# Early load of one expert weight block into the idle query/key area, with the expert activations moved and the slot counts adjusted in a two-layer attention and MoE kernel

A Trainium2 kernel in raw Bass, reviewed for correctness before it was run.

## The reference

~~~python
import math
import jax, jax.numpy as jnp
from jax import lax
import numpy as np
D_MODEL = 1024
BATCH = 1
SEQ = 256
DEPTH = 2
N_MIXERS = 3
Q_BLOCK = 128
ROPE_THETA = 10000.0
EPS = 1e-6
MAX_POS_OFFSET = 1024
SB_HEADS = 16
SB_HEAD_DIM = D_MODEL // SB_HEADS
MLA_HEADS = 16
MLA_Q_RANK = 384
MLA_KV_RANK = 256
MLA_NOPE = 64
MLA_ROPE = 32
MLA_V = 64
DIFF_HEADS = 8
DIFF_HEAD_DIM = D_MODEL // (2 * DIFF_HEADS)
N_GROUPS = 4
EXPERTS_PER_GROUP = 4
N_EXPERTS = N_GROUPS * EXPERTS_PER_GROUP
EXPERT_TOPK = 2
EXPERT_FF = 512
kernel_name = 'hybrid_sb_mla_diff_hmoe_adaln'
def rmsnorm(x, g):
    xf = x.astype(jnp.float32)
    y = xf * lax.rsqrt(jnp.mean(xf * xf, axis=-1, keepdims=True) + EPS)
    return (y * g.astype(jnp.float32)).astype(x.dtype)
def rope_tables(positions, dim):
    inv_freq = ROPE_THETA ** (-jnp.arange(0, dim, 2, dtype=jnp.float32) / dim)
    ang = positions.astype(jnp.float32)[..., None] * inv_freq
    return jnp.cos(ang), jnp.sin(ang)
def apply_rope(t, cos, sin):
    c = cos[:, None].astype(t.dtype)
    s = sin[:, None].astype(t.dtype)
    t1, t2 = jnp.split(t, 2, axis=-1)
    return jnp.concatenate([t1 * c - t2 * s, t2 * c + t1 * s], axis=-1)
def split_heads(t, n):
    b, s, _ = t.shape
    return t.reshape(b, s, n, -1).transpose(0, 2, 1, 3)
def merge_heads(t):
    b, h, s, d = t.shape
    return t.transpose(0, 2, 1, 3).reshape(b, s, h * d)
def block_mask(start, seq, strict):
    q_pos = start + jnp.arange(Q_BLOCK, dtype=jnp.int32)
    k_pos = jnp.arange(seq, dtype=jnp.int32)
    if strict:
        return k_pos[None, :] < q_pos[:, None]
    return k_pos[None, :] <= q_pos[:, None]
def sweep_query_blocks(fn, qs):
    b, _, s, _ = qs[0].shape
    nb = s // Q_BLOCK
    blocks = tuple(q.reshape(q.shape[0], q.shape[1], nb, Q_BLOCK, q.shape[3]).transpose(2, 0, 1, 3, 4) for q in qs)
    starts = jnp.arange(nb, dtype=jnp.int32) * Q_BLOCK
    out = lax.map(lambda a: fn(a[0], *a[1]), (starts, blocks))
    return out.transpose(1, 2, 0, 3, 4).reshape(b, out.shape[2], s, out.shape[-1])
def stick_breaking_attention(h, w_qkv, w_o):
    q, k, v = jnp.split(h @ w_qkv, 3, axis=-1)
    q, k, v = (split_heads(t, SB_HEADS) for t in (q, k, v))
    seq = k.shape[2]
    scale = SB_HEAD_DIM ** -0.5
    def blk(start, qb):
        z = jnp.einsum('bhqd,bhkd->bhqk', qb, k).astype(jnp.float32) * scale
        mask = block_mask(start, seq, True)
        log_beta = jax.nn.log_sigmoid(z)
        log_one_minus = jnp.where(mask, jax.nn.log_sigmoid(-z), 0.0)
        log_stick = lax.cumsum(log_one_minus, axis=3, reverse=True) - log_one_minus
        a = jnp.where(mask, jnp.exp(log_beta + log_stick), 0.0)
        return jnp.einsum('bhqk,bhkd->bhqd', a.astype(v.dtype), v)
    return merge_heads(sweep_query_blocks(blk, (q,))) @ w_o
def latent_attention(h, cos, sin, w_in, g_q, g_kv, w_q_up, w_kv_up, w_o):
    lat = h @ w_in
    c_q = rmsnorm(lat[..., :MLA_Q_RANK], g_q)
    c_kv = rmsnorm(lat[..., MLA_Q_RANK:MLA_Q_RANK + MLA_KV_RANK], g_kv)
    k_rope = apply_rope(lat[:, None, :, MLA_Q_RANK + MLA_KV_RANK:], cos, sin)[:, 0]
    q = split_heads(c_q @ w_q_up, MLA_HEADS)
    q_nope = q[..., :MLA_NOPE]
    q_rope = apply_rope(q[..., MLA_NOPE:], cos, sin)
    kv = split_heads(c_kv @ w_kv_up, MLA_HEADS)
    k_nope, v = kv[..., :MLA_NOPE], kv[..., MLA_NOPE:]
    seq = k_nope.shape[2]
    scale = (MLA_NOPE + MLA_ROPE) ** -0.5
    def blk(start, qn, qr):
        s = (jnp.einsum('bhqd,bhkd->bhqk', qn, k_nope)
             + jnp.einsum('bhqr,bkr->bhqk', qr, k_rope)).astype(jnp.float32) * scale
        s = jnp.where(block_mask(start, seq, False), s, -jnp.inf)
        p = jax.nn.softmax(s, axis=-1)
        return jnp.einsum('bhqk,bhkd->bhqd', p.astype(v.dtype), v)
    return merge_heads(sweep_query_blocks(blk, (q_nope, q_rope))) @ w_o
def differential_attention(h, cos, sin, w_qkv, lam_q1, lam_k1, lam_q2, lam_k2, g_sub, w_o, lambda_init):
    q, k, v = jnp.split(h @ w_qkv, 3, axis=-1)
    q = apply_rope(split_heads(q, 2 * DIFF_HEADS), cos, sin)
    k = apply_rope(split_heads(k, 2 * DIFF_HEADS), cos, sin)
    v = split_heads(v, DIFF_HEADS)
    f32 = jnp.float32
    lam = (jnp.exp(jnp.sum(lam_q1.astype(f32) * lam_k1.astype(f32)))
           - jnp.exp(jnp.sum(lam_q2.astype(f32) * lam_k2.astype(f32))) + lambda_init)
    b, seq = k.shape[0], k.shape[2]
    scale = DIFF_HEAD_DIM ** -0.5
    def blk(start, qb):
        s = jnp.einsum('bhqd,bhkd->bhqk', qb, k).astype(f32) * scale
        s = jnp.where(block_mask(start, seq, False), s, -jnp.inf)
        p = jax.nn.softmax(s, axis=-1).reshape(b, DIFF_HEADS, 2, Q_BLOCK, seq)
        a = p[:, :, 0] - lam * p[:, :, 1]
        return jnp.einsum('bhqk,bhkd->bhqd', a.astype(v.dtype), v)
    o = sweep_query_blocks(blk, (q,))
    o = rmsnorm(o, g_sub) * (1.0 - lambda_init)
    return merge_heads(o) @ w_o
def hierarchical_moe(h, w_group, b_group, w_router, b_router, w_gate_up, w_down):
    f32 = jnp.float32
    g_logits = (h @ w_group).astype(f32) + b_group.astype(f32)
    g_prob = jax.nn.softmax(g_logits, axis=-1)
    g_w, g_idx = lax.top_k(g_prob, 1)
    e_logits = ((h @ w_router).astype(f32) + b_router.astype(f32)).reshape(
        h.shape[0], h.shape[1], N_GROUPS, EXPERTS_PER_GROUP)
    g_onehot = jax.nn.one_hot(g_idx[..., 0], N_GROUPS, dtype=f32)
    e_in_group = jnp.sum(e_logits * g_onehot[..., None], axis=-2)
    top_logit, top_local = lax.top_k(e_in_group, EXPERT_TOPK)
    top_w = jax.nn.softmax(top_logit, axis=-1) * g_w
    expert_id = g_idx * EXPERTS_PER_GROUP + top_local
    gates = jnp.sum(jax.nn.one_hot(expert_id, N_EXPERTS, dtype=f32) * top_w[..., None], axis=-2)
    out = jnp.zeros_like(h)
    for e in range(N_EXPERTS):
        gt, up = jnp.split(h @ w_gate_up[e], 2, axis=-1)
        out = out + gates[..., e:e + 1].astype(h.dtype) * ((jax.nn.silu(gt) * up) @ w_down[e])
    return out
def diff_lambda_init(layer):
    return 0.8 - 0.6 * math.exp(-0.3 * layer)
def setup_inputs(seed: int = 0) -> dict:
    key = jax.random.key(seed)
    ks = iter(jax.random.split(key, 40))
    def nrm(shape, scale):
        return jax.random.normal(next(ks), shape, jnp.float32) * scale
    D = D_MODEL
    n_sb = len(range(0, DEPTH, N_MIXERS))
    n_mla = len(range(1, DEPTH, N_MIXERS))
    n_diff = len(range(2, DEPTH, N_MIXERS))
    x = nrm((BATCH, SEQ, D), 1.0)
    c = nrm((BATCH, D), 1.0)
    positions = jnp.arange(SEQ, dtype=jnp.int32)[None, :] + jax.random.randint(
        next(ks), (BATCH, 1), 0, MAX_POS_OFFSET, dtype=jnp.int32)
    gate_offset = jnp.zeros((6 * D,), jnp.float32).at[2 * D:3 * D].set(1.0).at[5 * D:].set(1.0)
    lat_w = MLA_Q_RANK + MLA_KV_RANK + MLA_ROPE
    return {
        'x': x,
        'c': c,
        'positions': positions,
        'norm_mix_g': 1.0 + nrm((DEPTH, D), 0.1),
        'norm_ffn_g': 1.0 + nrm((DEPTH, D), 0.1),
        'ada_w': nrm((DEPTH, D, 6 * D), 0.1 * D ** -0.5),
        'ada_b': nrm((DEPTH, 6 * D), 0.02) + gate_offset,
        'sb_w_qkv': nrm((n_sb, D, 3 * D), D ** -0.5),
        'sb_w_o': nrm((n_sb, D, D), D ** -0.5),
        'mla_w_in': nrm((n_mla, D, lat_w), D ** -0.5),
        'mla_g_q': 1.0 + nrm((n_mla, MLA_Q_RANK), 0.1),
        'mla_g_kv': 1.0 + nrm((n_mla, MLA_KV_RANK), 0.1),
        'mla_w_q_up': nrm((n_mla, MLA_Q_RANK, MLA_HEADS * (MLA_NOPE + MLA_ROPE)), MLA_Q_RANK ** -0.5),
        'mla_w_kv_up': nrm((n_mla, MLA_KV_RANK, MLA_HEADS * (MLA_NOPE + MLA_V)), MLA_KV_RANK ** -0.5),
        'mla_w_o': nrm((n_mla, MLA_HEADS * MLA_V, D), (MLA_HEADS * MLA_V) ** -0.5),
        'diff_w_qkv': nrm((n_diff, D, 3 * D), D ** -0.5),
        'diff_lam_q1': nrm((n_diff, DIFF_HEAD_DIM), 0.1),
        'diff_lam_k1': nrm((n_diff, DIFF_HEAD_DIM), 0.1),
        'diff_lam_q2': nrm((n_diff, DIFF_HEAD_DIM), 0.1),
        'diff_lam_k2': nrm((n_diff, DIFF_HEAD_DIM), 0.1),
        'diff_g_sub': 1.0 + nrm((n_diff, 2 * DIFF_HEAD_DIM), 0.1),
        'diff_w_o': nrm((n_diff, D, D), D ** -0.5),
        'moe_w_group': nrm((DEPTH, D, N_GROUPS), D ** -0.5),
        'moe_b_group': nrm((DEPTH, N_GROUPS), 0.01),
        'moe_w_router': nrm((DEPTH, D, N_EXPERTS), D ** -0.5),
        'moe_b_router': nrm((DEPTH, N_EXPERTS), 0.01),
        'moe_w_gate_up': nrm((DEPTH, N_EXPERTS, D, 2 * EXPERT_FF), D ** -0.5),
        'moe_w_down': nrm((DEPTH, N_EXPERTS, EXPERT_FF, D), EXPERT_FF ** -0.5),
        'final_g': 1.0 + nrm((D,), 0.1),
    }
def reference(x, c, positions, norm_mix_g, norm_ffn_g, ada_w, ada_b,
              sb_w_qkv, sb_w_o,
              mla_w_in, mla_g_q, mla_g_kv, mla_w_q_up, mla_w_kv_up, mla_w_o,
              diff_w_qkv, diff_lam_q1, diff_lam_k1, diff_lam_q2, diff_lam_k2, diff_g_sub, diff_w_o,
              moe_w_group, moe_b_group, moe_w_router, moe_b_router, moe_w_gate_up, moe_w_down,
              final_g):
    cos_mla, sin_mla = rope_tables(positions, MLA_ROPE)
    cos_diff, sin_diff = rope_tables(positions, DIFF_HEAD_DIM)
    c_act = jax.nn.silu(c)
    for i in range(DEPTH):
        mod = (c_act @ ada_w[i] + ada_b[i])[:, None, :]
        sh_m, sc_m, gt_m, sh_f, sc_f, gt_f = jnp.split(mod, 6, axis=-1)
        h = rmsnorm(x, norm_mix_g[i]) * (1.0 + sc_m) + sh_m
        kind, j = i % N_MIXERS, i // N_MIXERS
        if kind == 0:
            y = stick_breaking_attention(h, sb_w_qkv[j], sb_w_o[j])
        elif kind == 1:
            y = latent_attention(h, cos_mla, sin_mla, mla_w_in[j], mla_g_q[j], mla_g_kv[j],
                                 mla_w_q_up[j], mla_w_kv_up[j], mla_w_o[j])
        else:
            y = differential_attention(h, cos_diff, sin_diff, diff_w_qkv[j], diff_lam_q1[j], diff_lam_k1[j],
                                       diff_lam_q2[j], diff_lam_k2[j], diff_g_sub[j], diff_w_o[j],
                                       diff_lambda_init(i))
        x = x + gt_m * y
        h = rmsnorm(x, norm_ffn_g[i]) * (1.0 + sc_f) + sh_f
        x = x + gt_f * hierarchical_moe(h, moe_w_group[i], moe_b_group[i], moe_w_router[i], moe_b_router[i],
                                        moe_w_gate_up[i], moe_w_down[i])
    return rmsnorm(x, final_g)
_drawn_inputs = setup_inputs
def setup_inputs(seed=0):
    import zlib
    import numpy as np
    out = dict(_drawn_inputs(seed))
    spreads = {}
    factors = {'moe_b_router': 12.466}
    for name, (base, spread) in spreads.items():
        noise = np.random.default_rng([zlib.crc32(name.encode()), seed]).standard_normal(out[name].shape)
        drawn = base * np.exp(spread * noise) if base else spread * noise
        out[name] = __import__('jax').numpy.asarray(drawn.astype(out[name].dtype))
    for name, factor in factors.items():
        out[name] = (out[name] * factor).astype(out[name].dtype)
    return out
~~~

## The kernel before

This version passed the check below.

Parts that the change does not touch are left out, as marked.

~~~python
from contextlib import ExitStack
import concourse.bass as bass
import numpy as np
from concourse import mybir
F32 = mybir.dt.float32
F32R = mybir.dt.float32r
I32 = mybir.dt.int32
ALU = mybir.AluOpType
ACT = mybir.ActivationFunctionType
AX = mybir.AxisListType
P = 128
D = 1024
T = 256
KD = D // P
TT = T // P
HEADS = 16
DH = 64
QR, KVR, ROPE = 384, 256, 32
QK = DH + ROPE
NE, NG, EPG = 16, 4, 4
FF = 512
MOD = 6 * D // P
EPS = 1e-6
THETA = 10000.0
NEG = -1.0e30
CAP = 64
FEW = CAP
SLOTS = 8
SLOT = 4096
TQKV = 0
TWO0 = 20
TLAT = TWO0 + 8
TUP = TLAT + 6
TROT = TUP + 12
TKV = TROT + 5
TWO1 = TKV + 12
TEND = TWO1 + 8
def build(nc, x, c, positions, norm_mix_g, norm_ffn_g, ada_w, ada_b, sb_w_qkv, sb_w_o,
          mla_w_in, mla_g_q, mla_g_kv, mla_w_q_up, mla_w_kv_up, mla_w_o,
          moe_w_group, moe_b_group, moe_w_router, moe_b_router, moe_w_gate_up, moe_w_down,
          final_g, inv_freq, out):
    owner = []
    for j in range(TEND):
        alone = TWO0 <= j < TLAT or TUP + 8 <= j < TKV or j >= TWO1
        owner.append("v" if alone or j % 2 == 0 else "a")
    nth = [owner[:j + 1].count(owner[j]) for j in range(TEND)]
    stream = []
    uses = [0] * SLOTS
    where = {}
    def chunk(name, slot, src, k, n):
        uses[slot] += 1
        where[name] = (slot, uses[slot], k, n)
        stream.append((name, slot, src, k, n))
    def cols(w, a, b):
        return w[:, a:b].rearrange("(k p) n -> p k n", p=P)
    qkv_order = [("k", 0), ("q", 0), ("v", 0), ("k", 1), ("q", 1), ("v", 1)]
    phases = [[("ada0", i) for i in range(4)],
              [("ada0", i) for i in range(4, 12)] + [("ada1", i) for i in range(4)],
              [("ada1", i) for i in range(4, 12)]]
    ada_no = {a: n for n, a in enumerate(sum(phases, []))}
    def ada_chunk(a, slot):
        chunk(a, slot, cols(ada_w[int(a[0][3])], 512 * a[1], 512 * a[1] + 512), KD, 512)
    parts = [(0, 0), (1, 0), (0, 1), (1, 1), (0, 2), (1, 2)]
    def first_expert(n):
        stream.append((("expert", n), 3 * parts[n][0] + parts[n][1], None, 0, 0))
    for n, a in enumerate(phases[0]):
        ada_chunk(a, n)
    slot_of = {("k", 0): 4, ("q", 0): 5, ("v", 0): 0, ("k", 1): 3, ("q", 1): 1, ("v", 1): 2}
    slot_of.update({a: (6, 7, 4, 5)[n % 4] for n, a in enumerate(phases[1])})
    b0 = phases[1]
    for name in ([("k", 0), ("q", 0), b0[0], ("v", 0), b0[1], ("k", 1), ("q", 1), ("v", 1)] + b0[2:6] +
                 [0, 1, b0[6], 2] + b0[7:12] + [4]):
        if isinstance(name, int):
            first_expert(name)
        elif name[0] in ("q", "k", "v"):
            at = D * "qkv".index(name[0]) + 512 * name[1]
            chunk(name, slot_of[name], cols(sb_w_qkv[0], at, at + 512), KD, 512)
        else:
            ada_chunk(name, slot_of[name])
    for i in range(2):
        chunk(("wo0", i), 6 + i, cols(sb_w_o[0], 512 * i, 512 * i + 512), KD, 512)
    for n in (3, 5):
        first_expert(n)
    first = [len(stream), 0]
    base = [list(uses), 0]
    for s in range(6):
        uses[s] += NE // 2
    for i in range(2):
        chunk(("win", i), i, mla_w_in[0][512 * i:512 * i + 512].rearrange("(k p) n -> p k n", p=P), 4,
              QR + KVR + ROPE)
    chunk(("kvup", 0), 2, cols(mla_w_kv_up[0], 0, 2048), KVR // P, 2048)
    for i in range(2):
        chunk(("qup", i), 6 + i, cols(mla_w_q_up[0], 768 * i, 768 * i + 768), QR // P, 768)
    for n, a in enumerate(phases[2]):
        ada_chunk(a, 6 + n % 2)
    for i in range(2):
        chunk(("wo1", i), 6 + i, cols(mla_w_o[0], 512 * i, 512 * i + 512), KD, 512)
    for n in range(6):
        first_expert(n)
    first[1] = len(stream)
    base[1] = list(uses)
    with ExitStack() as ctx:
        def sb(name, shape, dt=F32):
            return ctx.enter_context(nc.sbuf_tensor(name, shape, dt))
        def sem(name):
            return ctx.enter_context(nc.semaphore(name))
        end = nc.sbuf_usable_end // 64 * 64
        side = [end - 2 * 4 * SLOT, end - 4 * SLOT]
        def at(name, shape, dt, offset):
            return nc.alloc_sbuf_tensor_at(name, shape, dt, offset=offset)
        ring = [sb(f"ring{s}", [P, SLOT]) for s in range(SLOTS - 2)]
        ring += [at(f"ring{6 + n}", [P, SLOT], F32, side[n]) for n in range(2)]
        xT = sb("xT", [P, KD, T])
        hT = sb("hT", [P, KD, T])
        big_at = nc.sbuf_base
        big = sb("big", [P, 4 * 8 * T])
        assert nc.sbuf_base == big_at + 4 * 4 * 8 * T
        QT, KT, OT = (big[:, n * 8 * T:(n + 1) * 8 * T].rearrange("p (k t) -> p k t", k=8) for n in (0, 1, 3))
        V = big[:, 2 * 8 * T:3 * 8 * T].rearrange("p (t n) -> p t n", t=TT)
# ... lines 120 to 137 left out
        rstd = sb("rstd", [P, 2, T])
        scratch = sb("scratch", [P, 10 * 384])
        sc = [[scratch[:, (2 * i + b) * 384:(2 * i + b + 1) * 384] for b in range(2)] for i in range(5)]
        st = [sb(f"st{b}", [P, 8]) for b in range(2)]
        wr = sb("wr", [P, 2, KD, NG + NE])
        br = sb("br", [P, 2, NG + NE])
        lg = sb("lg", [P, TT, NG + NE])
        mask = sb("mask", [P, TT, NE])
        slot_no = sb("slot_no", [P, CAP])
        most = sb("most", [P, 1])
        most_i = sb("most_i", [P, 1], I32)
        slot_gate = sb("slot_gate", [P, NE // 2])
        gates = sb("gates", [P, TT, NE])
        k_rope = sb("k_rope", [P, T])
        assert nc.sbuf_base <= side[0]
        zeros = bias_causal[:, P:2 * P]
        rowsA, rowsB = sc[2][0][:, 0:P], sc[2][1][:, 0:P]
        ada_rows = scratch[:, 0:512]
        slot_i = sc[1][0][:, 0:CAP].bitcast(I32)
        x_nat = V
        sq = V.rearrange("p t (k n) -> p (t k) n", n=T)
        lat = OT
        q_rope = [hT[:, 5, :], hT[:, 6, :], hT[:, 7, :], bias_strict[:, 0:T]]
        pos_i = sc[4][0][:, 0:T].bitcast(I32)
        raw_rope = [OT[:, 0, :], OT[:, 1, :], OT[:, 2, :], OT[:, 3, :], OT[:, 5, :]]
        ang, turns, sin_part = sc[3][0][:, 0:T], sc[3][1][:, 0:T], OT[:, 6, :]
        hg = [QT[:, 0:4, :], QT[:, 4:8, :]]
        silu = [sc[0][b][:, 0:T] for b in range(2)]
        gate_row = [sc[1][b][:, 0:T] for b in range(2)]
        diag = sc[2][0][:, 0:T].rearrange("p (t n) -> p t n", t=TT)
        GU = [[ring[3 * b + i][:, :].rearrange("p (k n) -> p k n", k=4) for i in range(2)] for b in range(2)]
        q_nope_w = ring[3][:, 0:3 * D].rearrange("p (k n) -> p k n", k=3)
        q_rope_w = KT[:, 0:6, :].rearrange("p (k a) t -> p k (a t)", k=3)
        k_nope_w = ring[4][:, 0:2 * D].rearrange("p (k n) -> p k n", k=2)
        k_rope_w = ring[4][:, 2 * D:2 * D + KD * P].rearrange("p (k n) -> p k n", k=KD)
        tok = [at(f"tok{n}", [P, TT, D], F32R, side[0] + n * 4 * TT * D) for n in range(2)]
        Y = [at(f"Y{n}", [P, D], F32R, big_at + 4 * (2 * 8 * T + n * D)) for n in range(2)]
        pick = at("pick", [P, TT, NE * CAP], F32R, side[1])
        pick_T = at("pick_T", [P, NE // 2, T], F32R, side[1] + 4 * TT * NE * CAP)
        XG = big[:, 0:KD * 2 * CAP].rearrange("p (k s) -> p k s", k=KD)
        silu_pair, h_pair = OT[:, 0:2, :].rearrange("p a t -> p (a t)"), OT[:, 2:4, :].rearrange("p a t -> p (a t)")
        hT_pair = big[:, 3 * 8 * T + 4 * T:3 * 8 * T + 6 * T].rearrange("p (f s) -> p f s", f=4)
        DN = [ring[3 * b + 2][:, :].rearrange("p (k n) -> p k n", k=4) for b in range(2)]
        banks = [ctx.enter_context(nc.psum_tensor(f"bank{b}", [P, 512], F32)) for b in range(8)]
        consts = sem("consts")
        pool_chain = sem("pool_chain")
        packed = sem("packed")
        dve_chain = sem("dve_chain")
        act_chain = sem("act_chain")
        x_loaded = sem("x_loaded")
        rows_loaded = sem("rows_loaded")
        small_loaded = sem("small_loaded")
        loaded = [sem(f"loaded{s}") for s in range(SLOTS)]
        x_turned = sem("x_turned")
        x_ready = sem("x_ready")
        rows_turned = sem("rows_turned")
        cols_ready = sem("cols_ready")
        c_ready = sem("c_ready")
        ada_done = sem("ada_done")
        ada_kept = sem("ada_kept")
        mod_done = sem("mod_done")
        mod_ready = sem("mod_ready")
        sq_ready = sem("sq_ready")
        ss_done = sem("ss_done")
        ms_ready = sem("ms_ready")
        std_ready = sem("std_ready")
        scaled_ready = sem("scaled_ready")
        h_ready = sem("h_ready")
        tile_done = sem("tile_done")
        tile_kept = {"v": sem("tile_kept_vector"), "a": sem("tile_kept_scalar")}
        trig_in = sem("trig_in")
        trig_ready = sem("trig_ready")
        z_done = sem("z_done")
        soft_ready = sem("soft_ready")
        sp_ready = sem("sp_ready")
# ... lines 213 to 217 left out
        o_ready = sem("o_ready")
        s_done = sem("s_done")
        masked_ready = sem("masked_ready")
        neg_ready = sem("neg_ready")
# ... lines 222 to 228 left out
        route_out = sem("route_out")
        gu_done = sem("gu_done")
        down_done = sem("down_done")
        hn_turned = sem("hn_turned")
        hn_high = sem("hn_high")
# ... lines 234 to 241 left out
        class PerLayer:
            def __init__(self, layer):
                def own(name):
                    return sem(f"{name}_{layer}")
                self.diag_ready = own("diag_ready")
                self.gate_done = own("gate_done")
# ... lines 248 to 265 left out
        gained_ready = sem("gained_ready")
        scale_ready = sem("scale_ready")
        y_turned = sem("y_turned")
        y_ready = sem("y_ready")
        stored = sem("stored")
        used_up = {}
        for a, n in ada_no.items():
            used_up[a] = (ada_done, n + 1)
        for half in range(2):
            used_up[("k", half)] = (tile_done, 10 * half + 4)
            used_up[("q", half)] = (tile_done, 10 * half + 8)
            used_up[("v", half)] = (tile_done, 10 * half + 10)
            used_up[("wo0", half)] = (tile_done, TWO0 + 4 * half + 4)
            used_up[("win", half)] = (tile_done, TUP)
            used_up[("qup", half)] = (packed, 5)
            used_up[("wo1", half)] = (tile_done, TWO1 + 4 * half + 4)
            used_up[("win", half)] = (tile_done, TUP)
        used_up[("kvup", 0)] = (tile_done, TWO1)
        def weights_of(layer, h):
            return sc[(3, (0, 4)[layer])[h // 2 % 2]][h % 2]
        def weights(name):
            slot, _, k, n = where[name]
            return ring[slot][:, 0:k * n].rearrange("p (k n) -> p k n", k=k)
        def wait_weights(eng, name):
            slot, use, _, _ = where[name]
            eng.wait_ge(loaded[slot], 16 * use)
        def wait_tiles(eng, last):
            for kind in "va":
                count = owner[:last + 1].count(kind)
                if count:
                    eng.wait_ge(tile_kept[kind], count)
        block = ctx.enter_context(nc.Block())
        @block.sync
        def _(sp):
            rows = [(rowsA, 0, c), (rowsA, KD, ada_b), (rowsB, 0, norm_mix_g), (rowsB, 2 * KD, norm_ffn_g),
                    (rowsB, 4 * KD, final_g.rearrange("(o n) -> o n", o=1)), (rowsB, 5 * KD, mla_g_q),
                    (rowsB, 5 * KD + 3, mla_g_kv)]
            for tile_, at, src in rows:
                r = src.shape[0] * src.shape[1] // P
                sp.dma_start(tile_[at:at + r, :], src.rearrange("o (r p) -> (o r) p", p=P)).then_inc(rows_loaded, 16)
            sp.dma_start(x_nat[:, :, :], x[0].rearrange("(t p) d -> p t d", p=P)).then_inc(x_loaded, 16)
            before = [None] * SLOTS
            def load(entry):
                name, slot, src, k, n = entry
                if before[slot] is not None:
                    sp.wait_ge(*before[slot])
                sp.dma_start(ring[slot][:, 0:k * n].rearrange("p (k n) -> p k n", k=k), src).then_inc(loaded[slot], 16)
                before[slot] = used_up[name]
            def load_expert_part(layer, b, part, e):
                slot = 3 * b + part
                if part < 2:
                    src = moe_w_gate_up[layer][e, 512 * part:512 * part + 512, :]
                else:
                    src = moe_w_down[layer][e, :, :]
                sp.dma_start(ring[slot][:, :].rearrange("p (k n) -> p k n", k=4),
                             src.rearrange("e (k p) n -> p (e k) n", p=P)).then_inc(loaded[slot], 16)
            def first_pair(layer, n):
                b, part = parts[n]
                sp.wait_ge(*before[3 * b + part])
                load_expert_part(layer, b, part, bass.ds(b, 1))
            def experts(layer):
                with sp.Fori(1, NE // 2) as i:
                    for b, part in parts:
                        if part < 2:
                            sp.wait_ge(gu_done, i * 8 + (64 * layer - 4 * (b == 0 and part == 0)))
                        else:
                            sp.wait_ge(down_done, i * 2 + (NE * layer + b - 1))
                        load_expert_part(layer, b, part, bass.ds(i * 2 + b, 1))
                for b in range(2):
                    before[3 * b] = before[3 * b + 1] = (gu_done, 64 * (layer + 1))
                    before[3 * b + 2] = (down_done, NE * layer + NE - 1 + b)
                before[3] = (tile_done, TUP + 8)
                before[4] = (tile_done, TKV + 8)
                before[6] = before[7] = (x_ready, 4 + 8 * (layer + 1))
            for layer in range(2):
                for entry in stream[first[layer - 1] if layer else 0:first[layer]]:
                    if entry[0][0] == "expert":
                        first_pair(layer, entry[0][1])
                    else:
                        load(entry)
                experts(layer)
            sp.wait_ge(y_ready, 4)
            sp.dma_start(out[0].rearrange("(t p) d -> p t d", p=P), V[:, :, :]).then_inc(stored, 16)
            sp.wait_ge(stored, 16)
        @block.gpsimd
        def _(pool):
            nc.gpsimd.memset(ident[:, :], 0.0).then_inc(pool_chain, 1)
            pool.wait_ge(pool_chain, 1)
            nc.gpsimd.affine_select(out=ident[:, :], in_=ident[:, :], compare_op=ALU.not_equal, fill=1.0, base=0,
                                    pattern=[[-1, P]], channel_multiplier=1).then_inc(consts, 1)
            nc.gpsimd.memset(ones[:, :], 1.0).then_inc(consts, 1)
            nc.gpsimd.memset(c_pad[:, :, :], 0.0).then_inc(consts, 1)
            nc.gpsimd.memset(row_sel[:, :], 0.0).then_inc(pool_chain, 1)
            for g in range(4):
                pool.wait_ge(pool_chain, 2 + g)
                ins = nc.gpsimd.affine_select(out=row_sel[:, :], in_=row_sel[:, :], compare_op=ALU.not_equal, fill=1.0,
                                              base=-32 * g, pattern=[[-1, 12]], channel_multiplier=1)
                ins.then_inc(pool_chain, 1) if g < 3 else ins.then_inc(consts, 1)
            pool.dma_start(pos_i, positions.broadcast_to([P, T])).then_inc(small_loaded, 16)
            pool.dma_start(freq[:, :], inv_freq.rearrange("(p o) -> p o", o=1)).then_inc(small_loaded, 16)
            for l in range(2):
# ... lines 367 to 369 left out
                pool.dma_start(br[:, l, NG:], moe_b_router[l:l + 1].broadcast_to([P, NE])).then_inc(small_loaded, 16)
            nc.gpsimd.iota(slot_i[:, :], pattern=[[1, CAP]], base=1, channel_multiplier=0)
            nc.gpsimd.memset(neg_ones[:, :], -1.0)
            for j in range(4):
# ... lines 374 to 380 left out
            nc.gpsimd.tensor_copy(slot_no[:, :], slot_i[:, :])
            nc.gpsimd.affine_select(out=neg_tri[:, :], in_=neg_tri[:, :], compare_op=ALU.is_ge, fill=0.0, base=0,
                                    pattern=[[-1, P]], channel_multiplier=1)
            nc.gpsimd.affine_select(out=strict[:, :], in_=strict[:, :], compare_op=ALU.is_gt, fill=0.0, base=0,
                                    pattern=[[1, P]], channel_multiplier=-1)
            for part in (0, 256):
                nc.gpsimd.affine_select(out=bias_strict[:, part:part + P], in_=bias_strict[:, part:part + P],
                                        compare_op=ALU.is_gt, fill=NEG, base=0, pattern=[[1, P]],
                                        channel_multiplier=-1)
                nc.gpsimd.affine_select(out=bias_causal[:, part:part + P], in_=bias_causal[:, part:part + P],
                                        compare_op=ALU.is_ge, fill=NEG, base=0, pattern=[[-1, P]],
                                        channel_multiplier=1)
            halves = rot[:, :].rearrange("p (b h j) -> p b h j", b=4, h=2)
            nc.gpsimd.affine_select(out=halves[:, :, 0, :], in_=halves[:, :, 0, :], compare_op=ALU.not_equal,
                                    fill=-1.0, base=-16, pattern=[[-32, 4], [-1, 16]], channel_multiplier=1)
            nc.gpsimd.affine_select(out=halves[:, :, 1, :], in_=halves[:, :, 1, :], compare_op=ALU.not_equal,
                                    fill=1.0, base=0, pattern=[[-32, 4], [-1, 16]],
                                    channel_multiplier=1).then_inc(consts, 1)
            for h in range(HEADS):
                pool.wait_ge(sp_ready, h + 1)
                for at in (0, 256):
# ... lines 402 to 404 left out
            def gate_experts(layer):
                q = per_layer[layer]
                pool.wait_ge(most_ready, layer + 1)
                with pool.If(pool.value_load(most_i[0:1, 0:1], min_val=0, max_val=T) > FEW):
                    with pool.Fori(0, NE // 2) as i:
                        for b in range(2):
# ... lines 411 to 415 left out
            def pack_mixer1():
                pool.wait_ge(gu_done, 4 * NE)
                pool.wait_ge(down_done, NE)
                for i in range(2):
                    wait_weights(pool, ("win", i))
# ... lines 421 to 440 left out
        def _(pe):
# ... lines 442 to 511 left out
            def scores0(h):
# ... lines 513 to 518 left out
                pe.matmul(z[:, 256:384], KT[r:r + 64, p, P:T], QT[r:r + 64, p, P:T], start=False, stop=False,
                          skip_group_check=True).then_inc(z_done, 1)
            def sticks(h):
                z, spm = banks[h % 4], sc[2][h % 2]
# ... lines 523 to 542 left out
            pe.wait_ge(consts, 5)
            for h in range(HEADS + 4):
                if h < HEADS:
                    scores0(h)
                if 2 <= h < HEADS + 2:
                    sticks(h - 2)
                if h >= 5 and h % 2 == 1:
                    values(0, (h - 5) // 2, a_ready)
                if h % 2 == 0 and h < 2 * (len(phases[1]) - 5):
                    ada(phases[1][5 + h // 2])
            ada_columns(1)
# ... lines 554 to 564 left out
            def moe(layer):
                pe.wait_ge(small_loaded, 160)
                for k in range(KD):
                    pe.wait_ge(h_ready, (8, 29)[layer] + k + 1)
                    for t in range(TT):
                        mm = pe.matmul(banks[7][:, t * 32:t * 32 + NG + NE], hT[:, k, t * P:(t + 1) * P],
                                       wr[:, layer, k, :], start=(k == 0 and t == 0), stop=(k == KD - 1),
                                       skip_group_check=True)
                mm.then_inc(logit_done, 1)
# ... lines 574 to 585 left out
                pe.matmul(banks[6][:, 32:32 + NE], ones[:, :], mask[:, 0, :], start=True, stop=False)
                pe.matmul(banks[6][:, 32:32 + NE], ones[:, :], mask[:, 1, :], start=False,
                          stop=True).then_inc(rank_done, 1)
                pe.wait_ge(most_ready, layer + 1)
                few = pe.value_load(most_i[0:1, 0:1], min_val=0, max_val=T)
                with pe.If(few > FEW):
                    pe.wait_ge(hn_ready, 4 * (layer + 1))
                    clear_accumulators()
                    dense_experts(layer)
                with pe.Else():
                    sparse_experts(layer)
                pe.drain().then_inc(acc_done, 1)
            def clear_accumulators():
                for b in range(4):
                    pe.matmul(banks[b][:, :], zeros[:, :], zeros[:, :].unsqueeze(1).broadcast_to([P, 4, P]),
                              start=True, stop=False, skip_group_check=True)
            def dense_experts(layer):
                q = per_layer[layer]
                with pe.Fori(0, NE // 2) as i:
                    for b in range(2):
                        pe.wait_ge(q.diag_ready, i * 2 + (b + 1))
                        for t in range(TT):
                            mm = pe.matmul(banks[6][:, t * P:(t + 1) * P], ones[:, :], diag[:, t, :],
                                           start=True, stop=True)
                        mm.then_inc(q.gate_done, 1)
                        for part in range(2):
                            pe.wait_ge(loaded[3 * b + part], i * 16 + 16 * (base[layer][3 * b + part] + 1))
                        for f in range(4):
                            pe.wait_ge(q.gu_read, i * 8 + (4 * b + f + 1))
                            for u in range(2):
                                for k in range(KD):
                                    mm = pe.matmul(banks[4 + f % 2][:, u * T:(u + 1) * T],
                                                   GU[b][k // 4][:, k % 4, u * FF + f * P:u * FF + (f + 1) * P],
                                                   hT[:, k, :], start=(k == 0), stop=(k == KD - 1))
                            mm.then_inc(gu_done, 1)
                        pe.wait_ge(loaded[3 * b + 2], i * 16 + 16 * (base[layer][3 * b + 2] + 1))
                        for f in range(4):
                            pe.wait_ge(q.hg_ready, i * 8 + (4 * b + f + 1))
                            for d in range(KD):
                                mm = pe.matmul(banks[d // 2][:, (d % 2) * T:(d % 2 + 1) * T],
                                               DN[b][:, f, d * P:(d + 1) * P], hg[b][:, f, :],
                                               start=False, stop=False, skip_group_check=True)
                        mm.then_inc(down_done, 1)
            def gather(layer, i, half):
                q = per_layer[layer]
                for d in range(4):
                    for t in range(TT):
                        for part in range(2):
                            mm = pe.matmul(banks[5 - half][:, d * P:(d + 1) * P],
                                           tok[part][:, t, (4 * half + d) * P:(4 * half + d + 1) * P],
                                           pick[:, t, bass.ds(i * (2 * CAP), 2 * CAP)], start=(t + part == 0),
                                           stop=(t + part == 2))
                mm.then_inc(q.gathered, 1)
            def gate_up(layer, i):
                q = per_layer[layer]
                pe.wait_ge(q.xg_kept["v"], i + 1)
                pe.wait_ge(q.xg_kept["a"], i + 1)
                for k in range(KD):
                    if k % 4 == 0:
                        for b in range(2):
                            slot = 3 * b + k // 4
                            pe.wait_ge(loaded[slot], i * 16 + 16 * (base[layer][slot] + 1))
                    for u in range(2):
                        for b in range(2):
                            mm = pe.matmul(banks[4 + u][CAP * b:CAP * (b + 1), :], XG[:, k, CAP * b:CAP * (b + 1)],
                                           GU[b][k // 4][:, k % 4, u * FF:(u + 1) * FF],
                                           start=(k == 0), stop=(k == KD - 1))
                    mm.then_inc(gu_done, 1)
            def turn_h(layer, i):
                q = per_layer[layer]
                pe.wait_ge(q.h_ready, i + 1)
                for f in range(4):
                    tr = pe.transpose(banks[4][:, f * P:(f + 1) * P], h_pair[:, f * P:(f + 1) * P], ident[:, :])
                tr.then_inc(q.h_turned, 1)
            def down(layer, i, first):
                q = per_layer[layer]
                pe.wait_ge(q.hT_ready, i + 1)
                if first:
                    pe.wait_ge(q.pick_T_kept["v"], 2)
                    pe.wait_ge(q.pick_T_kept["a"], 2)
                else:
                    pe.wait_ge(q.y_done, i)
                for b in range(2):
                    pe.wait_ge(loaded[3 * b + 2], i * 16 + 16 * (base[layer][3 * b + 2] + 1))
                for f in range(4):
                    for half in range(2):
                        for b in range(2):
                            mm = pe.matmul(banks[6 + half][CAP * b:CAP * (b + 1), :],
                                           hT_pair[:, f, CAP * b:CAP * (b + 1)],
                                           DN[b][:, f, 512 * half:512 * half + 512], start=(f == 0), stop=(f == 3))
                            if f == 3 and half == 1:
                                mm.then_inc(down_done, 1)
            def scatter(layer, i):
                first = isinstance(i, int) and i == 0
                q = per_layer[layer]
                pe.wait_ge(q.y_done, i + 1)
                for part in range(2):
                    for d in range(KD):
                        mm = pe.matmul(banks[d // 2][:, (d % 2) * T:(d % 2 + 1) * T], Y[part][:, d * P:(d + 1) * P],
                                       pick_T[:, bass.ds(i, 1), :].rearrange("p a t -> p (a t)"),
                                       start=(first and part == 0 and d % 2 == 0), stop=False, skip_group_check=True)
                mm.then_inc(q.scattered, 1)
            def sparse_experts(layer):
# ... lines 689 to 700 left out
                def turn_pick(b):
# ... lines 702 to 705 left out
                    tr.then_inc(q.pick_turned, 1)
                def pair(i, first=False, last=False):
                    gate_up(layer, i)
                    if first:
                        slot_gates()
                        turn_pick(0)
                    else:
                        scatter(layer, i - 1)
                    turn_h(layer, i)
                    if not last:
                        gather(layer, i + 1, 0)
                        pe.wait_ge(q.hT_ready, i + 1)
# ... lines 718 to 725 left out
                    down(layer, i, first)
                pair(0, first=True)
                pair(1)
                with pe.Fori(2, NE // 2 - 1) as i:
                    pair(i)
                pair(NE // 2 - 1, last=True)
                scatter(layer, NE // 2 - 1)
            moe(0)
# ... lines 734 to 737 left out
            for j in range(5):
                projection(lambda k: win[k // 4][:, k % 4, j * P:(j + 1) * P], lambda k: hT[:, k, :], KD,
                           h_before=16 if j == 0 else None)
            sum_squares(range(3), 24, ends=(0, 2))
            pe.wait_ge(packed, 2)
# ... lines 743 to 745 left out
            for p in range(8):
                projection(lambda k: q_nope_w[:, k, p * P:(p + 1) * P], lambda k: hT[:, k, :], 3,
                           h_before=24 if p == 0 else None)
            for g in range(4):
                projection(lambda k: q_rope_w[:, k, g * P:(g + 1) * P], lambda k: hT[:, k, :], 3)
            for g in range(5):
                wait_tiles(pe, TUP + 8 + g if g < 4 else TUP + 11)
                projection(lambda k: rot[:, :], lambda k: raw_rope[g], 1)
            wait_weights(pe, ("kvup", 0))
# ... lines 755 to 762 left out
            def scores1(h):
# ... lines 764 to 773 left out
                pe.matmul(s[:, P:384], q_rope[g][q:q + 32, P:T], k_rope[q:q + 32, :], start=False, stop=True,
                          skip_group_check=True, tile_position=(q, 0)).then_inc(s_done, 1)
            def turn(h):
                probs, pt = sc[1][h % 2], banks[2 + h % 2]
# ... lines 778 to 827 left out
        def _(dve):
# ... lines 829 to 852 left out
            def take_columns(phase):
# ... lines 854 to 859 left out
                for layer in range(2):
                    mine = [i for kind, i in phases[phase] if kind == f"ada{layer}"]
                    if mine:
# ... lines 863 to 867 left out
                        at += len(mine)
            def set_gain(slot, layer, scale_at, g):
                link(v.scalar_tensor_tensor(out=gs[:, slot, :], in0=mod[:, layer, scale_at:scale_at + KD], scalar=1.0,
                                            in1=g, op0=ALU.add, op1=ALU.mult))
# ... lines 872 to 1035 left out
            def sparse_experts(layer):
# ... lines 1037 to 1041 left out
                def keep_gathered(i):
                    dve.wait_ge(q.gathered, i * 2 + 1)
                    v.tensor_copy(XG[:, 0:4, :], banks[5][:, :].rearrange("p (k s) -> p k s", k=4)) \
                        .then_inc(q.xg_kept["v"], 1)
                def pair(i, first=False, last=False):
                    dve.wait_ge(q.act_ready, i + 1)
                    v.tensor_tensor(h_pair, silu_pair, banks[5][:, :], ALU.mult).then_inc(q.h_ready, 1)
# ... lines 1049 to 1106 left out
            def mask_max(h):
                dve.wait_ge(s_done, h + 1)
                if h >= 2:
                    dve.wait_ge(p_ready, 2 * (h - 1))
# ... lines 1111 to 1147 left out
        def _(act):
# ... lines 1149 to 1188 left out
            for h in range(HEADS + 3):
                if h < HEADS:
                    e = sc[1][h % 2][:, :]
                    act.wait_ge(z_done, h + 1)
                    if h >= 2:
                        act.wait_ge(sp_ready, h - 1)
# ... lines 1195 to 1228 left out
            def dense_experts(layer):
                q = per_layer[layer]
                with act.Fori(0, NE // 2) as i:
                    for b in range(2):
                        for f in range(4):
                            act.wait_ge(gu_done, i * 8 + (64 * layer + 4 * b + f + 1))
                            act.wait_ge(q.gu_read, i * 8 + (4 * b + f + 1))
                            s.activation(silu[f % 2], banks[4 + f % 2][:, 0:T], ACT.Silu).then_inc(q.silu_ready, 1)
            def sparse_experts(layer):
# ... lines 1238 to 1242 left out
                def keep_gathered(i):
                    act.wait_ge(q.gathered, i * 2 + 2)
                    s.activation(XG[:, 4:8, :], banks[4][:, :].rearrange("p (k s) -> p k s", k=4),
                                 ACT.Copy).then_inc(q.xg_kept["a"], 1)
                def pair(i, first=False, last=False):
                    act.wait_ge(gu_done, i * 8 + (64 * layer + 8))
                    s.activation(silu_pair, banks[4][:, :], ACT.Silu).then_inc(q.act_ready, 1)
                    if not last:
                        keep_gathered(i + 1)
                    if first:
                        keep_pick(1)
                        keep_pick(3)
                    act.wait_ge(down_done, i * 2 + (NE * layer + 2))
                    if not first:
                        act.wait_ge(q.scattered, i)
                    for half in range(2):
                        s.activation(Y[0][:, 512 * half:512 * half + 512], banks[6 + half][:, :], ACT.Copy,
                                     scale=slot_gate[:, bass.ds(i, 1)]).then_inc(q.y_high, 1)
                keep_gathered(0)
                pair(0, first=True)
# ... lines 1263 to 1287 left out
            for h in range(HEADS + 2):
# ... lines 1289 to 1296 left out
                if h >= 2:
                    g = h - 2
                    act.wait_ge(pt_done, g + 1)
                    if g >= 4:
                        act.wait_ge(o_done, HEADS + g - 3)
                    s.activation(weights_of(1, g), banks[2 + g % 2][:, 0:384], ACT.Copy).then_inc(aT_ready, 1)
            moe(1)
# ... lines 1304 to 1311 left out
_INS = ["x", "c", "positions", "norm_mix_g", "norm_ffn_g", "ada_w", "ada_b", "sb_w_qkv", "sb_w_o",
        "mla_w_in", "mla_g_q", "mla_g_kv", "mla_w_q_up", "mla_w_kv_up", "mla_w_o",
        "moe_w_group", "moe_b_group", "moe_w_router", "moe_b_router", "moe_w_gate_up", "moe_w_down", "final_g"]
def kernel(**inputs):
# ... lines 1316 to 1324 left out
    arrays["in_inv_freq"] = _np.tile(_np.float32(THETA) ** (-half), 2 * P // ROPE).astype(_np.float32)
    for name, a in arrays.items():
        args.append(nc.dram_tensor(name, a.shape, _mybir.dt.from_np(a.dtype), kind="ExternalInput").ap())
    args.append(nc.dram_tensor("out_0", (1, T, D), _mybir.dt.float32, kind="ExternalOutput").ap())
# ... lines 1329 to 1332 left out
~~~

## The change

The mixture-of-experts phase stalls early on because the second expert pair's weights can only be fetched once the first pair has released its ring slots. The query and key buffers are idle once the last attention score is computed, so the change treats them as a spare slot and loads the first half of expert 2's gate/up weights there ahead of the MoE phase. The gathered tokens `XG` move to `scratch` and the dense path's `hg` moves to `V`, which leaves the area free. Load counts, waits and weight selection are adjusted for the one load that slot 0 no longer makes.

~~~diff
--- before.py
+++ after.py
@@ -83,9 +83,9 @@
         first_expert(n)
     first = [len(stream), 0]
     base = [list(uses), 0]
     for s in range(6):
-        uses[s] += NE // 2
+        uses[s] += NE // 2 - (s == 0)
     for i in range(2):
         chunk(("win", i), i, mla_w_in[0][512 * i:512 * i + 512].rearrange("(k p) n -> p k n", p=P), 4,
               QR + KVR + ROPE)
     chunk(("kvup", 0), 2, cols(mla_w_kv_up[0], 0, 2048), KVR // P, 2048)
@@ -160,12 +160,13 @@
         q_rope = [hT[:, 5, :], hT[:, 6, :], hT[:, 7, :], bias_strict[:, 0:T]]
         pos_i = sc[4][0][:, 0:T].bitcast(I32)
         raw_rope = [OT[:, 0, :], OT[:, 1, :], OT[:, 2, :], OT[:, 3, :], OT[:, 5, :]]
         ang, turns, sin_part = sc[3][0][:, 0:T], sc[3][1][:, 0:T], OT[:, 6, :]
-        hg = [QT[:, 0:4, :], QT[:, 4:8, :]]
+        hg = [V[:, b, :].rearrange("p (f t) -> p f t", f=4) for b in range(2)]
         silu = [sc[0][b][:, 0:T] for b in range(2)]
         gate_row = [sc[1][b][:, 0:T] for b in range(2)]
         diag = sc[2][0][:, 0:T].rearrange("p (t n) -> p t n", t=TT)
+        spare = big[:, 0:SLOT]
         GU = [[ring[3 * b + i][:, :].rearrange("p (k n) -> p k n", k=4) for i in range(2)] for b in range(2)]
         q_nope_w = ring[3][:, 0:3 * D].rearrange("p (k n) -> p k n", k=3)
         q_rope_w = KT[:, 0:6, :].rearrange("p (k a) t -> p k (a t)", k=3)
         k_nope_w = ring[4][:, 0:2 * D].rearrange("p (k n) -> p k n", k=2)
@@ -173,9 +174,9 @@
         tok = [at(f"tok{n}", [P, TT, D], F32R, side[0] + n * 4 * TT * D) for n in range(2)]
         Y = [at(f"Y{n}", [P, D], F32R, big_at + 4 * (2 * 8 * T + n * D)) for n in range(2)]
         pick = at("pick", [P, TT, NE * CAP], F32R, side[1])
         pick_T = at("pick_T", [P, NE // 2, T], F32R, side[1] + 4 * TT * NE * CAP)
-        XG = big[:, 0:KD * 2 * CAP].rearrange("p (k s) -> p k s", k=KD)
+        XG = scratch[:, 512:512 + KD * 2 * CAP].rearrange("p (k s) -> p k s", k=KD)
         silu_pair, h_pair = OT[:, 0:2, :].rearrange("p a t -> p (a t)"), OT[:, 2:4, :].rearrange("p a t -> p (a t)")
         hT_pair = big[:, 3 * 8 * T + 4 * T:3 * 8 * T + 6 * T].rearrange("p (f s) -> p f s", f=4)
         DN = [ring[3 * b + 2][:, :].rearrange("p (k n) -> p k n", k=4) for b in range(2)]
         banks = [ctx.enter_context(nc.psum_tensor(f"bank{b}", [P, 512], F32)) for b in range(8)]
@@ -187,8 +188,9 @@
         x_loaded = sem("x_loaded")
         rows_loaded = sem("rows_loaded")
         small_loaded = sem("small_loaded")
         loaded = [sem(f"loaded{s}") for s in range(SLOTS)]
+        spare_loaded = sem("spare_loaded")
         x_turned = sem("x_turned")
         x_ready = sem("x_ready")
         rows_turned = sem("rows_turned")
         cols_ready = sem("cols_ready")
@@ -280,8 +282,22 @@
             used_up[("qup", half)] = (packed, 5)
             used_up[("wo1", half)] = (tile_done, TWO1 + 4 * half + 4)
             used_up[("win", half)] = (tile_done, TUP)
         used_up[("kvup", 0)] = (tile_done, TWO1)
+        def gate_up_weights(i, b, part):
+            if isinstance(i, int) and (i, b, part) == (1, 0, 0):
+                return spare.rearrange("p (k n) -> p k n", k=4)
+            return GU[b][part]
+        def wait_expert(eng, layer, i, b, part):
+            slot = 3 * b + part
+            before = base[layer][slot]
+            if slot == 0:
+                if isinstance(i, int) and i == 1:
+                    eng.wait_ge(spare_loaded, 16 * (layer + 1))
+                    return
+                if not isinstance(i, int) or i > 1:
+                    before -= 1
+            eng.wait_ge(loaded[slot], i * 16 + 16 * (before + 1))
         def weights_of(layer, h):
             return sc[(3, (0, 4)[layer])[h // 2 % 2]][h % 2]
         def weights(name):
             slot, _, k, n = where[name]
@@ -323,9 +339,18 @@
                 b, part = parts[n]
                 sp.wait_ge(*before[3 * b + part])
                 load_expert_part(layer, b, part, bass.ds(b, 1))
             def experts(layer):
-                with sp.Fori(1, NE // 2) as i:
+                sp.wait_ge(z_done if layer == 0 else s_done, HEADS)
+                sp.dma_start(spare.rearrange("p (k n) -> p k n", k=4),
+                             moe_w_gate_up[layer][2, 0:512, :].rearrange("(k p) n -> p k n", p=P)).then_inc(spare_loaded, 16)
+                for b, part in parts[1:]:
+                    if part < 2:
+                        sp.wait_ge(gu_done, 64 * layer + 8)
+                    else:
+                        sp.wait_ge(down_done, NE * layer + b + 1)
+                    load_expert_part(layer, b, part, bass.ds(2 + b, 1))
+                with sp.Fori(2, NE // 2) as i:
                     for b, part in parts:
                         if part < 2:
                             sp.wait_ge(gu_done, i * 8 + (64 * layer - 4 * (b == 0 and part == 0)))
                         else:
@@ -600,33 +625,37 @@
                     pe.matmul(banks[b][:, :], zeros[:, :], zeros[:, :].unsqueeze(1).broadcast_to([P, 4, P]),
                               start=True, stop=False, skip_group_check=True)
             def dense_experts(layer):
                 q = per_layer[layer]
-                with pe.Fori(0, NE // 2) as i:
+                def pair(i):
                     for b in range(2):
                         pe.wait_ge(q.diag_ready, i * 2 + (b + 1))
                         for t in range(TT):
                             mm = pe.matmul(banks[6][:, t * P:(t + 1) * P], ones[:, :], diag[:, t, :],
                                            start=True, stop=True)
                         mm.then_inc(q.gate_done, 1)
                         for part in range(2):
-                            pe.wait_ge(loaded[3 * b + part], i * 16 + 16 * (base[layer][3 * b + part] + 1))
+                            wait_expert(pe, layer, i, b, part)
                         for f in range(4):
                             pe.wait_ge(q.gu_read, i * 8 + (4 * b + f + 1))
                             for u in range(2):
                                 for k in range(KD):
                                     mm = pe.matmul(banks[4 + f % 2][:, u * T:(u + 1) * T],
-                                                   GU[b][k // 4][:, k % 4, u * FF + f * P:u * FF + (f + 1) * P],
+                                                   gate_up_weights(i, b, k // 4)[:, k % 4, u * FF + f * P:u * FF + (f + 1) * P],
                                                    hT[:, k, :], start=(k == 0), stop=(k == KD - 1))
                             mm.then_inc(gu_done, 1)
-                        pe.wait_ge(loaded[3 * b + 2], i * 16 + 16 * (base[layer][3 * b + 2] + 1))
+                        wait_expert(pe, layer, i, b, 2)
                         for f in range(4):
                             pe.wait_ge(q.hg_ready, i * 8 + (4 * b + f + 1))
                             for d in range(KD):
                                 mm = pe.matmul(banks[d // 2][:, (d % 2) * T:(d % 2 + 1) * T],
                                                DN[b][:, f, d * P:(d + 1) * P], hg[b][:, f, :],
                                                start=False, stop=False, skip_group_check=True)
                         mm.then_inc(down_done, 1)
+                pair(0)
+                pair(1)
+                with pe.Fori(2, NE // 2) as i:
+                    pair(i)
             def gather(layer, i, half):
                 q = per_layer[layer]
                 for d in range(4):
                     for t in range(TT):
@@ -642,14 +671,13 @@
                 pe.wait_ge(q.xg_kept["a"], i + 1)
                 for k in range(KD):
                     if k % 4 == 0:
                         for b in range(2):
-                            slot = 3 * b + k // 4
-                            pe.wait_ge(loaded[slot], i * 16 + 16 * (base[layer][slot] + 1))
+                            wait_expert(pe, layer, i, b, k // 4)
                     for u in range(2):
                         for b in range(2):
                             mm = pe.matmul(banks[4 + u][CAP * b:CAP * (b + 1), :], XG[:, k, CAP * b:CAP * (b + 1)],
-                                           GU[b][k // 4][:, k % 4, u * FF:(u + 1) * FF],
+                                           gate_up_weights(i, b, k // 4)[:, k % 4, u * FF:(u + 1) * FF],
                                            start=(k == 0), stop=(k == KD - 1))
                     mm.then_inc(gu_done, 1)
             def turn_h(layer, i):
                 q = per_layer[layer]
@@ -665,9 +693,9 @@
                     pe.wait_ge(q.pick_T_kept["a"], 2)
                 else:
                     pe.wait_ge(q.y_done, i)
                 for b in range(2):
-                    pe.wait_ge(loaded[3 * b + 2], i * 16 + 16 * (base[layer][3 * b + 2] + 1))
+                    wait_expert(pe, layer, i, b, 2)
                 for f in range(4):
                     for half in range(2):
                         for b in range(2):
                             mm = pe.matmul(banks[6 + half][CAP * b:CAP * (b + 1), :],
~~~

## The check

The check is the build for the chip, then a run in the instruction-level simulator with its race detector on. The run must end, and the outputs must be finite and agree with the reference within bounds. The ways it can end:

A. it passes
B. a data race: two accesses to the same memory (SBUF, PSUM or DRAM) that nothing orders, a PSUM bank conflict among them
C. a semaphore race: a wait that different increments can meet, or an increment or clear that is not ordered with a wait and can change what the wait sees
D. deadlock or hang: instructions wait on each other for ever, whether the build finds the cycle, the simulator stops, or the run times out
E. NaN or inf turns up in an output or on the way
F. wrong values: finite, but they differ from the reference by more than the check allows
G. a read of memory that was never written or still holds another tile's data, or an access out of bounds
H. the build refuses the kernel: no space, an operand or instruction that the hardware rules do not allow, or a check of the builder such as low-precision accumulation
I. the chip stops the program with an error

## The review, before the run

**Spare area: ownership.** `spare = big[:, 0:SLOT]` covers elements 0 to 4095 of `big`, which is exactly `QT` and `KT`.
- The DMA waits on `z_done if layer == 0 else s_done` at 16. Each score function increments once per head, on its last shown matmul. Matmuls complete in order, so 16 means every score read of `QT` and `KT` is finished.
- The earlier evacuation writes into `QT` and `KT` precede those reads, so they are ordered as well.
- The old MoE tenants of this area, `XG` and `hg`, have both moved.
- The next writer in layer 0 is `pack_mixer1`, which fills `q_rope_w` in `KT`. It waits for `gu_done` at `4 * NE` = 64, after pair 1 has read the spare. The mixer's `QT` tiles come later still in PE order.

**Spare area: data.** The source is `moe_w_gate_up[layer][2, 0:512, :]`. That is pair 1, b = 0, part 0, viewed as [128, 4, 1024] like `GU`. `gate_up_weights` picks it only for the integer triple (1, 0, 0). Both `pair(1)` calls pass an integer, and the loops start at 2.

**Slot 0 counts.**
- Loads per layer are expert 0 plus i = 2..7, which makes 7. This matches `uses[s] += NE // 2 - (s == 0)`.
- The wait at i = 0 is 16·(base+1). At i ≥ 2, after `before -= 1`, it is 16·(base+i). The load for i = 2 is number base+2, and the last is base+7.
- `win` then takes use base+8, so `base[1]` is consistent in layer 1.
- Slots 1 to 5 still load 1+1+6 = 8 times, with unchanged waits.
- `spare_loaded` reaches 16 and then 32, matching `16 * (layer + 1)`. The second DMA is issued long after PE consumed the first.

**Overwrites.**
- The peeled SP step waits for `gu_done` at 64·layer+8 before reloading slots 3, 1 and 4. It waits for `down_done` at NE·layer+b+1 before slots 2 and 5. These are the values the old loop produced at i = 1.
- At i = 2 slot 0 waits for 12, although its last reader finished at 4. That is late but safe.

**Deadlock.**
- SP now blocks on the sixteenth score. The loads attention needs (`ada` chunks, `wo0`/`wo1`, first experts) all come earlier in the stream.
- Pair 0 needs no further SP action. It yields 8 `gu_done` and 2 `down_done`, which releases every peeled load.
- Pair 1 starts from the spare and slot 3, both already issued, so the wait for 12 is met. The dense order also works: after b = 0 there are 4 and 1, after b = 1 there are 8 and 2.

**`XG` in scratch.**
- It occupies 512 to 1535. It stays clear of `ada_rows` (0 to 511) and ends where `diag` begins (1536).
- It overlaps `silu[1]` and both `gate_row` buffers, but those belong to the dense branch.
- It also overlaps attention buffers in `sc[0]` and `sc[1]`. Their use leads through PE work to `gathered`, which both writers wait for.
- PE waits for both `xg_kept` semaphores before reading. The gather for i+1 is issued after gate/up of i, so the single buffer is not overwritten early.
- PE's `drain` before `acc_done` protects reuse in the next mixer.

**`hg` in `V`.** `V[:, b, :]` is 1024 wide and splits into 4 by 256, the shape `hg[b][:, f, :]` needs. `Y` shares `V`, but only in the sparse branch. The squares for the norm were consumed before routing.

**Shapes, dtypes, numerics.** The spare, `XG` and `hg` remain F32 and the arithmetic is unchanged. The spare is fully written before it is read. PSUM use does not change. One added semaphore should fit under the 256 on the core, of which some are reserved.

**Least trusted place.** `XG`'s new home in `scratch` deserves the least trust. Omitted routing or slot-gate code could use `sc[0]` or `sc[1]` directly while sparse pairs run. The visible aliases show no such use, and the chosen bounds fit exactly between `ada_rows` and `diag`.

Chances: A 0.83, B 0.07, C 0.01, D 0.03, E 0.01, F 0.03, G 0.01, H 0.01, I 0.00.

Forecast: A

## The result

The version passed the check.

## Which parts matter

Each of these was run through the same check:

- the change without its part at lines 646 to 669 (from `slot = 3 * b + k // 4`) of the kernel before: deadlocked ("DeadlockException: Deadlock detected! / simulate(): machine quiescent with 8 timeline(s) still parked — deadlock: /   core 0 I-2132: parked on SemWait { wait: SyncWait { sync_type: semaphore, id: 108, ant_name: Some("loaded0"), wait_mode: sem_ge_imm, wait_value: Some(64), wait_reg: None }, receive_overhead_ns: 12 }")

## Why

**Slot 0 bookkeeping decides this change.** In layer 0, slot 0 first takes `("ada0", 0)` and `("v", 0)`, so `base[0][0]` is 2. Expert 0 is the third load, and its wait is 48. Pair 1 no longer loads slot 0, so the fourth load is the one SP makes on loop trip i = 2.

`wait_expert` follows this. At i = 1 it waits on `spare_loaded` at `16 * (layer + 1)`. At i ≥ 2 it applies `before -= 1`, so i = 2 waits for 64 and i = 7 for 144. That makes seven expert loads, which matches `uses[s] += NE // 2 - (s == 0)`.

**The run with a part left out shows the slip.** With the old lines back in `gate_up`, pair 1 waits for `16 + 16 * (2 + 1)` = 64 on `loaded0`. That is the parked wait in the message.
- In PE order this wait comes after `pair(0)` and before any gate/up matmul of pair 1, so `gu_done` is 8.
- In SP order, the fourth slot 0 load comes after the spare load and the five peeled loads. Pair 0's 8 `gu_done` and 2 `down_done` release those five.
- SP then reaches trip i = 2 of the loop, where `64 * layer - 4 * (b == 0 and part == 0)` plus 16 gives 12.
- PE waits for the fourth load. SP waits for four increments that only pair 1 can make. SP's own parked line is not printed; its position follows from the counts.

The same part also restores the old wait in `down`. That wait concerns slots 2 and 5, whose counts are unchanged, so it plays no role. The restored code would also have read pair 1's first weights from `ring[0]`, but the run stopped before that.

Leaving `uses` at 8 for slot 0 would have put the `("win", 0)` wait one load too high, and `wait_weights(pool, ("win", i))` would starve (not run).

**The spare area.** `spare` is `big[:, 0:SLOT]`, which is exactly `QT` and `KT`. The DMA follows `sp.wait_ge(z_done if layer == 0 else s_done, HEADS)`. Each head increments once, on the last score matmul shown, so 16 means the score reads are over. The next writer appears to be `pack_mixer1` (most of its body is left out), which waits for `gu_done` at `4 * NE` = 64; pair 1's reads end at 16. A lower count in the first wait would let the DMA overwrite operands of later heads (not run).

**`XG` and `hg` had to move.** Left at `big[:, 0:KD * 2 * CAP]`, `XG` would share bytes with the spare (not run). Its new range is 512 to 1535 of `scratch`, between `ada_rows` and `diag`. Its writers wait for `gathered`, which PE raises after its attention work. PE reads it only after both `xg_kept` counts.

**Peeled reloads.** `gu_done` at `64 * layer + 8` and `down_done` at `NE * layer + b + 1` are what the old loop computed at i = 1. Slot 0 waits for 12, although its last reader ended at 4 (layer 0 counts).

**What is not settled.** The parked wait is an immediate, and 64 fits only the sparse `pair(1)` in layer 0. That run therefore took the sparse branch there. The dense edits (`hg` in `V`, the peeled `pair`) are not shown to be exercised by any run, and layer 1's branch is not shown. The guard on `z_done` and the move of `XG` were not tested separately.

## On a chip

The simulator pass does not show that the early load saves time on a chip, and nothing shown exercises the dense branch in layer 0. That a DMA's data has landed once its full increment of 16 arrives rests on the Trainium skill's DMA page, and the code gives the spare load its own semaphore with one load in flight.

## The review in hindsight

The forecast was right. The deciding step was the "Slot 0 counts" list: seven loads per layer, the lowered base from i = 2 on, and `spare_loaded` at `16 * (layer + 1)`. The run with a part left out deadlocked at exactly that place, on `loaded0` at 64, the value the review's formula gives for i = 2 once `base[0][0]` = 2 is filled in.

The deadlock paragraph also held. It noted that the slot 0 wait for 12 is met because pair 1 starts from the spare, which is the link the reverted lines cut.

Two limits are real. The review kept `base` symbolic, although the stream construction gives 2 directly. It also checked the dense branch beside the sparse one without asking which the inputs select, so its assurance there is by reading only. It named `XG` in `scratch` as the least trusted place, while the one part tested alone was the waits and weight selection in the sparse `gate_up` and `down`.

## What to carry to other kernels

When one load is taken out of a slot that is counted by a cumulative semaphore, recompute every later wait on that slot with real numbers, in the planner, the loader and each consumer. A consumer left on the old count waits for the next load, and that load may itself wait for the consumer's progress, as the counts of the deadlocked run show. Where a kernel branches at run time, work out which branch the check takes before counting the other branch's edits as tested.
